# A change to a kernel

A Trainium2 kernel in Tile. Each change is traced through the code before it is run; then its result is given, and at the end why.

## The inputs

From the reference program:

~~~python
D_MODEL = 1024
BATCH = 1
SEQ = 1024
DEPTH = 1
CONV_CH = D_MODEL
CONV_WIDTH = 31
N_HEADS = 16
HEAD_DIM = 64
ATTN_DIM = N_HEADS * HEAD_DIM
DILATION_GROUPS = ((128, 1), (512, 4), (2048, 16))
ATTN_BLOCK = 128
D_FF = 2816
FFN_CONV_WIDTH = 3
EPS = 1e-6
SPLITS = (2 * CONV_CH, 2 * CONV_CH + ATTN_DIM, 2 * CONV_CH + 2 * ATTN_DIM, 2 * CONV_CH + 3 * ATTN_DIM)
IN_COLS = 2 * CONV_CH + 3 * ATTN_DIM + 2 * D_MODEL
kernel_name = "hybrid_conformer_conv_dilated_attn_block"
_drawn_inputs = setup_inputs
def setup_inputs(seed: int = 0) -> dict:
    key = jax.random.key(seed)
    ks = jax.random.split(key, 18)
    f32 = jnp.float32
    def nrm(k, shape, scale):
        return jax.random.normal(k, shape, f32) * scale
    return {
        'x': nrm(ks[0], (BATCH, SEQ, D_MODEL), 1.0),
        'norm1_g': 1.0 + nrm(ks[1], (DEPTH, D_MODEL), 0.1),
        'w_in': nrm(ks[2], (DEPTH, D_MODEL, IN_COLS), D_MODEL ** -0.5),
        'gate_b': nrm(ks[3], (DEPTH, 2 * D_MODEL), 0.02),
        'conv_w': nrm(ks[4], (DEPTH, CONV_WIDTH, CONV_CH), CONV_WIDTH ** -0.5),
        'conv_b': nrm(ks[5], (DEPTH, CONV_CH), 0.02),
        'conv_norm_g': 1.0 + nrm(ks[6], (DEPTH, CONV_CH), 0.1),
        'w_conv_out': nrm(ks[7], (DEPTH, CONV_CH, D_MODEL), CONV_CH ** -0.5),
        'q_norm_g': 1.0 + nrm(ks[8], (DEPTH, HEAD_DIM), 0.1),
        'k_norm_g': 1.0 + nrm(ks[9], (DEPTH, HEAD_DIM), 0.1),
        'w_attn_out': nrm(ks[10], (DEPTH, ATTN_DIM, D_MODEL), ATTN_DIM ** -0.5),
        'w_out': nrm(ks[11], (DEPTH, D_MODEL, D_MODEL), D_MODEL ** -0.5),
        'norm2_g': 1.0 + nrm(ks[12], (DEPTH, D_MODEL), 0.1),
        'w_up': nrm(ks[13], (DEPTH, D_MODEL, 2 * D_FF), D_MODEL ** -0.5),
        'ffn_conv_w': nrm(ks[14], (DEPTH, FFN_CONV_WIDTH, 2 * D_FF), FFN_CONV_WIDTH ** -0.5),
        'ffn_conv_b': nrm(ks[15], (DEPTH, 2 * D_FF), 0.02),
        'w_down': nrm(ks[16], (DEPTH, D_FF, D_MODEL), D_FF ** -0.5),
    }
def setup_inputs(seed=0):
    import zlib
    import numpy as np
    out = dict(_drawn_inputs(seed))
    spreads = {}
    factors = {'gate_b': 8.0, 'conv_b': 4.126, 'q_norm_g': 4.121, 'k_norm_g': 3.58, 'ffn_conv_b': 4.043}
    for name, (base, spread) in spreads.items():
        noise = np.random.default_rng([zlib.crc32(name.encode()), seed]).standard_normal(out[name].shape)
        drawn = base * np.exp(spread * noise) if base else spread * noise
        out[name] = __import__('jax').numpy.asarray(drawn.astype(out[name].dtype))
    for name, factor in factors.items():
        out[name] = (out[name] * factor).astype(out[name].dtype)
    return out
~~~

## The kernel

This version passes the check below. Parts that the changes do not touch are left out, as marked.

~~~python
from collections import deque
from contextlib import ExitStack
import numpy as np
import concourse.bass as bass
import concourse.bacc as bacc
import concourse.tile as tile
from concourse import mybir
from concourse.bass_utils import run_bass_kernel_spmd
from concourse.masks import make_identity
from concourse._compat import with_exitstack
F32 = mybir.dt.float32
F32R = mybir.dt.float32r
AF = mybir.ActivationFunctionType
ALU = mybir.AluOpType
AX = mybir.AxisListType
PSUM = bass.MemoryType.PSUM
DRAM = bass.MemoryType.DRAM
P = 128
D = 1024
T = 1024
KT = D // P
H = 16
DH = 64
DFF = 2816
FT = DFF // P
CW = 31
FW = 3
EPS = 1e-6
LAG = 2
# ... lines 30 to 38 stand in the diff
COVER = 15
C_CW = 0
C_CB = C_CW + KT * CW
C_CG = C_CB + KT
C_GB = C_CG + KT
C_FW = C_GB + 2 * KT
C_FB = C_FW + 2 * FT * FW
C_QG = C_FB + 2 * FT
C_KG = C_QG + 1
C_N = C_KG + 1
@with_exitstack
def block_kernel(ctx: ExitStack, tc: tile.TileContext, x, xT, x0, g2, pack, mask,
                 w_first, w_ch, w_qkv, w_co, w_ao, w_o, w_up, w_down, out):
    nc = tc.nc
    act, dve, pool, pe, sp = nc.scalar, nc.vector, nc.gpsimd, nc.tensor, nc.sync
    cst = ctx.enter_context(tc.tile_pool(name="cst", bufs=1))
    wp = ctx.enter_context(tc.tile_pool(name="wp", bufs=1))
    psA = ctx.enter_context(tc.tile_pool(name="psA", bufs=2, space=PSUM))
    psB = ctx.enter_context(tc.tile_pool(name="psB", bufs=4, space=PSUM))
    dr = ctx.enter_context(tc.tile_pool(name="dr", bufs=1, space=DRAM))
    def big_ps(name):
        return psA.tile([P, T], F32, tag="A", name=name)
    def bank_ps(name):
        return psB.tile([P, 512], F32, tag="B", name=name)
    pk = cst.tile([P, C_N], F32, name="pk")
    ident = cst.tile([P, P], F32, name="ident")
    ones = cst.tile([P, P], F32, name="ones")
    mhalf = cst.tile([P, 8], F32, name="mhalf")
    qkg = cst.tile([P, 1], F32, name="qkg")
    warm = cst.tile([P, 8], F32, name="warm")
    def split(hi, lo, src):
        act.activation(hi, src, AF.Copy)
        dve.tensor_tensor(out=lo, in0=src, in1=hi.bitcast(F32), op=ALU.subtract)
    def stage(src, name):
        raw = wp.tile([P, 1024], F32, tag="raw", bufs=4, name=f"raw_{name}")
        sp.dma_start(raw.rearrange("p (a b) -> p a b", a=src.shape[1]) if len(src.shape) == 3 else raw, src)
        return raw
    def wsplit(src, name):
        hi = wp.tile([P, 1024], F32R, tag="whi", bufs=4, name=f"hi_{name}")[:, : src.shape[1]]
        lo = wp.tile([P, 1024], F32R, tag="wlo", bufs=4, name=f"lo_{name}")[:, : src.shape[1]]
        split(hi, lo, src)
        return hi, lo
    def wpiece(src, name, raw=None):
        raw = stage(src, name) if raw is None else raw
        hi, lo = wsplit(raw, name)
        if len(src.shape) == 3:
            hi = hi.rearrange("p (a b) -> p a b", a=src.shape[1])
            lo = lo.rearrange("p (a b) -> p a b", a=src.shape[1])
        return hi, lo
    def rstd_of(dst, ssq, n, tmp):
        dve.tensor_scalar(tmp, ssq, 1.0 / n, EPS, op0=ALU.mult, op1=ALU.add)
        pool.tensor_tensor(out=dst, in0=tmp, in1=mhalf[:, : tmp.shape[1]], op=ALU.pow)
    def gemm_half(o, w, actT, half):
        hi, lo = w
        ah, al = actT[0][half], actT[1][half]
        for k in range(KT):
            pe.matmul(o, hi[:, k, :], ah[:, k, :], start=(k == 0), stop=False)
            pe.matmul(o, hi[:, k, :], al[:, k, :], start=False, stop=False)
            pe.matmul(o, lo[:, k, :], ah[:, k, :], start=False, stop=(k == KT - 1))
            yield
    def gemm_ch(ps, w, actT):
        for half in range(2):
            for _ in gemm_half(ps[:, half * 512 : half * 512 + 512], w, actT, half):
                pass
    def gemm_tok(ps, actT, wpieces, tt):
        half, c0 = tt // 4, (tt % 4) * P
        for k in range(KT):
            hi, lo = wpieces[k // 2]
            ah = actT[0][half][:, k, c0 : c0 + P]
            al = actT[1][half][:, k, c0 : c0 + P]
            pe.matmul(ps, ah, hi[:, k % 2, :], start=(k == 0), stop=False)
            pe.matmul(ps, ah, lo[:, k % 2, :], start=False, stop=False)
            pe.matmul(ps, al, hi[:, k % 2, :], start=False, stop=(k == KT - 1))
    def product(o, wh, wl, bh, bl, start):
        for k in range(4):
            pe.matmul(o, wh[:, k, :], bh[:, k, :], start=(start and k == 0), stop=False, skip_group_check=not start)
            pe.matmul(o, wh[:, k, :], bl[:, k, :], start=False, stop=False, skip_group_check=not start)
            end = pe.matmul(o, wl[:, k, :], bh[:, k, :], start=False, stop=(k == 3), skip_group_check=not start)
        return end
    four = lambda t: t.rearrange("p (a b) -> p a b", b=P)
    def spill(dst, src):
        sp.dma_start(dst.bitcast(F32), src.bitcast(F32))
    def fetch(dst, src):
        sp.dma_start(dst.bitcast(F32), src.bitcast(F32))
# ... lines 123 to 125 left out
    dst_ = [[dr.tile([512, 2], F32, name=f"dst{i}_{h}") for h in range(H)] for i in range(2)]
# ... lines 127 to 148 left out
    def piece_high(age=0):
        if pieces and count[2] - pieces[0][3] >= age:
            hi, lo, src, _ = pieces.popleft()
            highs.append(act.activation(hi, src, AF.Copy))
# ... lines 153 to 157 left out
    def side_steps(hT, da, firsts, seconds):
# ... lines 159 to 172 left out
        def gate(c, half):
            def go(w):
# ... lines 175 to 186 left out
                act.activation(sg, gp, AF.Copy)
                sp.dma_start(dgate[c][:, half * 512 : half * 512 + 512], sg)
                yield
            uses.append((w_ch[16 + c], f"gt{c}", go))
        def conv_out(c, half):
            def go(w):
# ... lines 193 to 200 left out
                act.activation(ya, yp, AF.Copy)
                (sp if c < 4 else act).dma_start(dya[c][:, half * 512 : half * 512 + 512], ya)
                yield
            uses.append((w_co[c], f"co{c}", go))
        for half in (1, 0):
            for c in firsts:
                gate(c, half)
        for half in range(2):
# ... lines 209 to 232 left out
    def load_split(dst, src, half, name, ks=range(0, KT, 2)):
# ... lines 234 to 249 left out
    if True:
# ... lines 251 to 261 left out
        def first_weights(k):
            for i, c in enumerate(sides(k)):
                sp.dma_start(of_piece(raw0, k)[:, c],
                             w_first[k].rearrange("p c -> (p c)").rearrange("(i p c) -> i p c", i=len(sides(k)), p=P)[i])
        for k in range(KT):
            if k:
                sp.dma_start(xk(0, k), xT[0, k])
            else:
                sp.dma_start(xt_[0][0][:, 0 : KT + 512], x0)
            first_weights(k)
        xn = [None] * 8
        def natural(tt):
            xn[tt] = t4(f"xn_{tt}") if tt > 1 else p1.tile([P, CW - 1 + T], F32, tag="apad", bufs=10, name=f"xn_{tt}")[:, 0:T]
            return sp.dma_start(xn[tt], x[tt * P : (tt + 1) * P, :])
        for tt in range(4, 8):
            natural(tt)
        for i in range(4):
            sp.dma_start(xts[1][i], xT[1, 2 * i : 2 * i + 2].rearrange("k p t -> p k t"))
# ... lines 280 to 312 left out
        def high(half, k, scale=None):
            kw = {} if scale is None else {"scale": scale}
            act.activation(hT[0][half][:, k, :], xk(half, k), AF.Copy, **kw)
# ... lines 316 to 330 left out
        def first_split(k):
            raw, hi, lo = (of_piece(t, k) for t in (raw0, *wfirst))
            for c in sides(k):
                act.activation(hi[:, c], raw[:, c], AF.Copy)
                dve.tensor_tensor(out=lo[:, c], in0=raw[:, c], in1=hi[:, c].bitcast(F32), op=ALU.subtract)
        glu0 = {}
        def pair(c, half, ks, passes, which):
            o = glu0[c, half][which]
            at = slice((2 * c + which) * P, (2 * c + which + 1) * P)
            for k in ks:
                for wa, ha in passes:
                    pe.matmul(o, of_piece(wfirst[wa], k)[:, at], hT[ha][half][:, k, :],
# ... lines 343 to 372 left out
        with tc.manual_schedule(engines={ENG.Activation, ENG.DVE, ENG.PE}):
# ... lines 374 to 376 left out
            act.activation(bias2, ones[:, 0:KT], AF.Copy)
            act.activation(ones_r, ones, AF.Copy)
# ... lines 379 to 397 left out
            with tc.issue_after(last_x.ins):
                sp.dma_start(pk, pack)
# ... lines 400 to 402 left out
            for k in range(KT):
# ... lines 404 to 409 left out
                if k % 2:
                    sp.dma_start(dh[:, k - 1 : k + 1, 512:1024], xts[1][k // 2])
# ... lines 412 to 420 left out
            act.activation(rows[0], spread0, AF.Copy)
# ... lines 422 to 426 left out
            for k in range(KT):
# ... lines 428 to 431 left out
                if k % 2:
                    sp.dma_start(dh[:, k - 1 : k + 1, 0:512], xts[0][k // 2])
# ... lines 434 to 463 left out
        def conv_branch():
# ... lines 465 to 468 left out
            for c in range(8):
# ... lines 470 to 478 left out
                act.activation(o, zo[:, 0:513], AF.Copy, scale=wo(0))
                for out_, src, w, n in ((e, ze, we, 16), (o, zo, wo, 15), (s_, z, ws, 16)):
                    size = out_.shape[1]
                    if src is zo:
# ... lines 483 to 516 left out
        def qkv_tail(ch, tt, qn):
# ... lines 518 to 523 left out
            if kind == 0:
                act.activation(qh, pt, AF.Copy, scale=qkg)
# ... lines 526 to 533 left out
        for ch in range(6):
            kind, g8 = ch % 3, ch // 3
            wpieces = [wpiece(w_qkv[kind * 2 + g8, :, 2 * j : 2 * j + 2, :], f"qkv{ch}_{j}") for j in range(4)]
            for tt in range(8):
# ... lines 538 to 540 left out
                if len(tails) > LAG:
                    t = tails.pop(0)
                    if t is not None:
                        qkv_tail(*t)
        assert all(t is None for t in tails)
# ... lines 546 to 579 left out
        def token_forms(i):
# ... lines 581 to 585 left out
            sp.dma_start(r21.bitcast(F32), dh[:, 4 + 2 * i : 6 + 2 * i, 0:512])
# ... lines 587 to 621 left out
        def head(h):
            hp, r, g8 = h // 2, (h % 2) * DH, h // 8
            q = p2.tile([P, T], F32R, tag="q", bufs=2, name=f"q_{h}")
            kh = p2.tile([P, T], F32R, tag="kh", bufs=2, name=f"kh_{h}")
            kl = p2.tile([P, T], F32R, tag="kl", bufs=2, name=f"kl_{h}")
            m = p2.tile([P, 640], F32, tag="m", bufs=2, name=f"m_{h}")
            for s in range(2):
                fetch(q[s * DH : (s + 1) * DH, :], dq[g8][s][r : r + DH, hp % 4, :])
                fetch(kh[s * DH : (s + 1) * DH, :], dk[g8][0][r : r + DH, hp % 4, :])
                fetch(kl[s * DH : (s + 1) * DH, :], dk[g8][1][r : r + DH, hp % 4, :])
            sp.dma_start(m, mask[h])
            return q, kh, kl, m
# ... lines 634 to 638 left out
        tiles = {}
# ... lines 640 to 653 left out
        def parts(n, which, name):
            src = raws[n][which] if which != "s4" else halves(raws[n][0])[1]
            if isinstance(src, list):
                hi, lo = (wp.tile([P, 1024], F32R, tag=f"w{a}", bufs=4, name=f"{a}_{name}_{n}") for a in ("hi", "lo"))
                for c, t in zip(HALVES, src):
# ... lines 659 to 668 left out
        for i, t in enumerate(raws[0][1]):
            sp.dma_start(four(t), w_ch[16 + PAIRS[0][1]][:, 4 * i : 4 * i + 4])
# ... lines 671 to 686 left out
        def begun(n):
            c11[n] = quarter(f"c11_{n}")
            act.activation(c11[n], xz[n][:, 0:512], AF.Copy)
            tt_(c11[n], xz[n][:, 512:1024], c11[n], add)
            sp.dma_start(dgate[PAIRS[n][0]][:, 0:512], c11[n])
        with tc.manual_schedule(engines=hand):
# ... lines 693 to 696 left out
            for n, (a, b) in enumerate(PAIRS):
                X = xz[n][:, 0:512]
                Y = bank_ps(f"gy_{n}")
                (sh, sl), (gh, gl) = pw[n]["s12"], pw[n]["s3"]
                inner = 0 < n < N - 1
                if n + 2 < N:
                    load(n + 2, 0)
                if n == 3:
                    p1_cm.__exit__(None, None, None)
                    p2_cm = tc.tile_pool(name="ph2", bufs=1, reuse_waits="tile")
                    p2 = p2_cm.__enter__()
                    pool2.append(p2)
                if n + 1 < N:
                    load(n + 1, 1)
                if n == 3:
                    tiles[0] = head(0)
                parts(n, "s4", "s4")
                if n == 0:
                    fourth()
                if inner:
                    parts(n + 1, 0, "v")
                product(X, sh[:, 4:8], sl[:, 4:8], *form["t2"], False)
                c12 = quarter(f"c12_{n}")
                act.activation(c12, X, AF.Copy)
                product(Y, sh[:, 0:4], sl[:, 0:4], *form["t1"], True)
                p5 = quarter(f"p5_{n}")
                act.activation(p5, Y, AF.Copy)
                if n == N - 1:
                    act.activation(warm, mhalf, AF.Exp)
                if n == 0:
                    rs8 = conv_factors()
                if n == 2:
                    for c in (2, 3, 4, 5):
                        conv_result(c)
                product(X, gh[:, 0:4], gl[:, 0:4], *b12, False)
                if n == 1:
                    conv_spread(rs8)
                tt_(p5, X, p5, add)
                sp.dma_start(dgate[b][:, 512:1024], p5)
                if n + 1 < N:
                    sums(n + 1)
                if inner:
                    xz[n + 1] = big_ps(f"gx_{n + 1}")
                    for i in range(2):
                        product(xz[n + 1][:, i * 512 : i * 512 + 512], *(t[:, 4 * i : 4 * i + 4] for t in pw[n + 1]["v"]),
                                *left[i], True)
                    parts(n + 1, 2, "s12")
                    begun(n + 1)
                    for c in {1: (0, 1), 2: (6, 7)}.get(n, ()):
                        conv_result(c)
                else:
                    product(Y, *pw[n]["s4"], *b22, False)
                    tt_(c12, Y, c12, add)
                    if n + 1 < N:
                        parts(n + 1, 2, "s12")
                product(X, gh[:, 4:8], gl[:, 4:8], *form["t4"], False)
                c21 = quarter(f"c21_{n}")
                act.activation(c21, X, AF.Copy)
                sp.dma_start(dgate[b][:, 0:512], c21)
                if inner:
                    product(Y, *pw[n]["s4"], *b22, False)
                if n + 1 < N:
                    parts(n + 1, 1, "s3")
                if inner:
                    tt_(c12, Y, c12, add)
                sp.dma_start(dgate[a][:, 512:1024], c12)
        for i in range(2):
            fetch(b12[i], db12[i])
        pT_cm.__exit__(None, None, None)
    p2b_cm = tc.tile_pool(name="ph2b", bufs=1, side="right", reuse_waits="tile")
    p2b = p2b_cm.__enter__()
    if True:
        gates = side_steps(hT, da, (), LATE)
        vals = {}
        laid = {}
        def ready2(tag, shape, dt, bufs, name):
            return laid.pop(tag) if tag in laid else p2b.tile(shape, dt, tag=tag, bufs=bufs, name=name)
        def values(h):
            v = p2b.tile([P, 8, P], F32R, tag="v", bufs=2, name=f"v_{h}")
            fetch(v, dv[h // 8].rearrange("(t p) h d -> p h t d", p=P)[:, h % 8])
            vf = p2b.tile([P, 4, P], F32R, tag="vf", bufs=2, name=f"vf_{h}")
            fetch(vf, dv[h // 8][0:512].rearrange("(j r) h d -> j h r d", r=4)[:, h % 8])
            vals[h] = v, vf
# ... lines 780 to 785 stand in the diff
        def least(pt, s, m, nm):
            dve.tensor_tensor_reduce(out=pt, in0=s, in1=m, scale=-1.0, scalar=3e38,
                                     op0=ALU.add, op1=ALU.min, accum_out=nm)
        score_banks = []
        def score(h, tiles, units):
            q, kh, kl, m = tiles
            made = []
            if not score_banks:
                pair = big_ps(f"s_{h}_{units[0]}")
                score_banks.extend((pair[:, 512:], pair[:, :512]))
            s = score_banks.pop()
            tag, size = ("pf", 512) if units == ("far",) else ("p" + "".join(map(str, units)),
                                                            sum((i + 1 - lowest(i)) * P for i in units))
# ... lines 799 to 806 stand in the diff
                    least(pt, s[:, r * P : (r + 1) * P], m[:, 512:640], own[h][:, 1, r, 0:1])
                    made.append(pts[h, "far", r])
                return made
            at = 0
            for i in units:
                ks = slice(lowest(i) * P, (i + 1) * P)
                c = slice(at, at + ks.stop - ks.start)
                at = c.stop
                scored(s[:, c], q[:, i * P : (i + 1) * P], kh[:, ks], kl[:, ks])
                st = own[h][:, 0, i - 4] if i > 3 else ready2("st", [P, 8], F32, 4, f"st_{h}_{i}")
                pts[h, i] = whole[:, c], st
                made.append((s[:, c], m[:, 512 - c.stop + c.start : 512], *pts[h, i]))
            for sc, mc, pt, st in made:
                least(pt, sc, mc, st[:, 0:1])
            return [u[2:] for u in made]
        def powers(pt, st):
            act.activation(pt, pt, AF.Exp, bias=st[:, 0:1], scale=-1.0, accum_out=st[:, 1:2])
        def times(pt, f):
            pool.tensor_scalar(pt, pt, f, 1.0, op0=ALU.mult, op1=ALU.mult)
        def share(pt, st):
            dve.reciprocal(st[:, 2:3], st[:, 1:2])
            times(pt, st[:, 2:3])
        near_of = lambda t: t.rearrange("(i p) c -> p i c", p=P)
        far_of = lambda t: t.rearrange("(j r) c -> j r c", r=4)
        own, other = {}, {}
        def statistics(h):
            own[h] = ready2("own", [P, 2, 4, 2], F32, 2, f"own_{h}")
# ... lines 834 to 840 stand in the diff
        def combine(h):
            o, t = own.pop(h), other.pop(h)
            f = ready2("both", [P, 2, 4], F32, 2, f"both_{h}")
            dve.tensor_tensor(out=f, in0=o[:, :, :, 0], in1=t[:, :, :, 0], op=ALU.subtract)
            dve.tensor_scalar(f, f, 80.0, None, op0=ALU.min)
            act.activation(f, f, AF.Exp)
            dve.tensor_tensor(out=f, in0=f, in1=t[:, :, :, 1], op=ALU.mult)
            dve.tensor_tensor(out=f, in0=f, in1=o[:, :, :, 1], op=ALU.add)
            dve.reciprocal(f, f)
            for r in range(4):
                times(pts[h, "far", r][0], f[:, 1, r : r + 1])
            for i in (7, 6, 4, 5):
                times(pts[h, i][0], f[:, 0, i - 4 : i - 3])
        FLIPS = (((0,), (1,), (2, 3), ()), (("far",), (4,), (5,), (6, 7, 3)))
        def flip(h, half, group):
            pp = bank_ps(f"pp_{h}_{half}_{group[0]}")
            ph = ready2("ph", [P, 512], F32R, 3, f"ph_{h}_{half}_{group[0]}")
            pl = ready2("pl", [P, 512], F32R, 3, f"pl_{h}_{half}_{group[0]}")
            uses = []
            def turn(n, pt):
                pe.transpose(pp[:, n * P : (n + 1) * P], pt, ident)
            if group == ("far",):
                for r in range(4):
                    turn(r, pts[h, "far", r][0])
                    uses.append((("far", r), slice(r * P, (r + 1) * P)))
                c = slice(0, 512)
            else:
                used = []
                for kt in group:
                    q0 = max(kt, 4 * half)
                    q1 = 5 if kt == 3 and half else 4 * half + 4
                    first = 0 if kt == 3 and half else 1 if kt % 4 == 3 else q0 - 4 * half
                    for n, i in enumerate(range(q0, q1)):
                        turn(first + n, pts[h, i][0][:, (kt - lowest(i)) * P : (kt - lowest(i) + 1) * P])
                    cols = slice(first * P, (first + q1 - q0) * P)
                    uses.append(((kt, slice((q0 - 4 * half) * P, (q1 - 4 * half) * P)), cols))
                    used.append(cols)
                c = slice(min(u.start for u in used), max(u.stop for u in used))
            order, runs = ((lambda t: t, lambda t: t) if group == ("far",) else
                           (by_fourth, lambda t: t.rearrange("p (i r a) -> p i r a", r=4, a=32)))
            split(runs(ph[:, c]), runs(pl[:, c]), order(pp[:, c]))
            return h, half, group, ph, pl, uses
        outs, read_out = {}, {}
        def weigh(h, half, group, ph, pl, uses):
            v, vf = vals[h]
            groups = [g for g in FLIPS[half] if g]
            if group == groups[0]:
                outs[h, half] = bank_ps(f"o_{h}_{half}")
            o = outs[h, half]
            opens, last = group == groups[0], group == groups[-1]
            for n, ((kt, cs), c) in enumerate(uses):
                w, dst, runs = ((vf[:, cs], o.rearrange("p (i r a) -> p r i a", i=4, r=4)[:, cs],
                                 lambda t: t.rearrange("p (i a) -> p i a", a=32))
                                if kt == "far" else (v[:, kt], o[:, cs], lambda t: t))
                pe.matmul(dst, w, runs(ph[:, c]), start=opens and n == 0, stop=False, skip_group_check=True)
                pe.matmul(dst, w, runs(pl[:, c]), start=False, stop=last and n == len(uses) - 1,
                          skip_group_check=True)
            return (h, half) if last else None
        def result(h, half):
            r = (h % 2) * DH
            o = outs.pop((h, half))
            cs = slice(half * 512, half * 512 + 512)
            tmp = ready2("ot", [P, 512], F32, 2, f"ot_{h}_{half}")
            read_out[h, half] = act.activation(tmp.rearrange("p (i a r) -> p i a r", i=4, r=4),
                                               o.rearrange("p (i r a) -> p i a r", i=4, r=4), AF.Copy)
            for i in range(2):
                sp.dma_start(do_[i][r : r + DH, h // 2, cs], tmp[i * DH : (i + 1) * DH, :])
        def fill(n):
            for _ in range(n):
                next(gates, None)
        hb2, o_sums, o_highs, settled_o = [], [], [], []
        def o_fetch(half, k):
            cs = slice(half * 512, half * 512 + 512)
            raw = stage(do_[0][:, k : k + 2, cs], f"o_{half}{k}").rearrange("p (a b) -> p a b", a=2)
            hi, lo = (oT[i][half][:, k : k + 2, :] for i in range(2))
            fetch(lo, do_[1][:, k : k + 2, cs])
            return raw, hi, lo
        def o_step(new):
            if o_highs:
                raw, hi, lo = o_highs.pop()
                settled_o.append(dve.tensor_tensor(out=lo, in0=raw, in1=hi.bitcast(F32), op=ALU.subtract))
            if o_sums:
                raw, hi, lo = o_sums.pop()
                act.activation(hi, raw, AF.Copy)
                o_highs.append((raw, hi, lo))
            if new:
                raw, hi, lo = new.pop(0)
                dve.tensor_tensor(out=raw, in0=raw, in1=lo.bitcast(F32), op=ALU.add)
                o_sums.append((raw, hi, lo))
        SCORES = (((3,), (2,), (1,), (0,)), (("far",), (7,), (6,), (4, 5)))
        slots = [(h, half, n) for h in range(H) for half in ((1, 0) if h < H - 1 else (0, 1)) for n in range(4)]
        pts = {}
        late, done = [], None
        for tag, n, dt, bufs in (("pf", 512, F32, 2), ("p7", 512, F32, 2), ("p6", 384, F32, 2), ("p45", 512, F32, 2),
                                 ("p3", 512, F32, 2), ("p2", 384, F32, 2), ("p1", 256, F32, 2), ("p0", 128, F32, 2),
                                 ("st", 8, F32, 4), ("ph", 512, F32R, 3), ("pl", 512, F32R, 3), ("ot", 512, F32, 2)):
            laid[tag] = ready2(tag, [P, n], dt, bufs, f"{tag}_first")
# ... lines 938 to 955 stand in the diff
                    new = score(h, tiles[h], SCORES[half][n])
                for unit in late:
                    share(*unit)
# ... lines 959 to 964 stand in the diff
                    if FLIPS[fhalf][fn]:
                        flips.append(flip(fh, fhalf, FLIPS[fhalf][fn]))
                for w in pend:
                    done = weigh(*w) or done
                pend = flips
                late = []
# ... lines 971 to 978 stand in the diff
                    late = new
                elif cur is not None and n in (0, 3):
                    give(h, 1 if n == 0 else 0)
                    take(h, 0 if n == 0 else 1)
                if at == len(slots):
                    p2_cm.__exit__(None, None, None)
                    hb2.append(ctx.enter_context(tc.tile_pool(name="hb2a", bufs=1, reuse_waits="tile")))
                    oT = [[hb2[0].tile([P, KT, 512], F32R, tag=f"hb{a}0", name=f"oT{a}0")] for a in range(2)]
# ... lines 987 to 993 stand in the diff
                piece_high(2)
            for _ in gates:
                piece_low()
                piece_high()
                o_step(heads)
    p2b_cm.__exit__(None, None, None)
    hb2.append(ctx.enter_context(tc.tile_pool(name="hb2b", bufs=1, reuse_waits="tile")))
    def hb2_tile(shape, dt, tag, name):
        return hb2[int(tag[3])].tile(shape, dt, tag=tag, name=name)
    p3_cm = tc.tile_pool(name="ph3", bufs=1, reuse_waits="tile")
    p3 = p3_cm.__enter__()
    if True:
        for a in range(2):
            oT[a].append(hb2_tile([P, KT, 512], F32R, f"hb{a}1", f"oT{a}1"))
        with tc.issue_after(settled_o[3].ins):
            ao_first = [wpiece(w_ao[c], f"ao{c}") for c in range(4)]
        for k in range(0, KT, 2):
            later = [o_fetch(1, k)]
            for _ in range(3):
                o_step(later)
        mT = hb_tiles(hb1, "mT")
        gb2 = p3.tile([P, D], F32, name="gb2")
        sp.dma_start(gb2, bass.AP(tensor=g2.tensor, offset=g2.offset, ap=[[0, P], [1, D]]))
        def merge(c, w, half, between=None):
            cs = slice(half * 512, half * 512 + 512)
            gg = p3.tile([P, 3, 512], F32, tag="e", bufs=3, name=f"gg_{c}_{half}")
            ga, gb, ya = gg[:, 0], gg[:, 1], gg[:, 2]
            sp.dma_start(ga, dgate[c][:, cs])
            sp.dma_start(gb, dgate[8 + c][:, cs])
            sp.dma_start(ya, dya[c][:, cs])
            with tc.issue_after((read_out[H - 1, 1] if c or half else highs[-2]).ins):
                act.activation(ga, ga, AF.Sigmoid, bias=pk[:, C_GB + c : C_GB + c + 1])
                act.activation(gb, gb, AF.Sigmoid, bias=pk[:, C_GB + 8 + c : C_GB + 9 + c])
            dve.tensor_tensor(out=ya, in0=ya, in1=ga, op=ALU.mult)
            yp = bank_ps(f"yb_{c}_{half}")
            for _ in gemm_half(yp, w, oT, half):
                pass
            with ExitStack() as behind:
                if between is not None:
                    between(behind)
                dve.tensor_tensor(out=gb, in0=yp, in1=gb, op=ALU.mult)
                dve.tensor_tensor(out=ya, in0=ya, in1=gb, op=ALU.add)
                hi, lo = mT[0][half][:, c, :], mT[1][half][:, c, :]
                return (act.activation(hi, ya, AF.Copy),
                        dve.tensor_tensor(out=lo, in0=ya, in1=hi.bitcast(F32), op=ALU.subtract))
        def wo_piece(j, i, behind=None):
            raw = stage(w_o[j, :, 2 * i : 2 * i + 2, :], f"wo{j}_{i}")
            hi = wp.tile([P, 1024], F32R, tag="whi", bufs=4, name=f"hi_wo{j}_{i}")
            lo = wp.tile([P, 1024], F32R, tag="wlo", bufs=4, name=f"lo_wo{j}_{i}")
            high_ = act.activation(hi, raw, AF.Copy)
            low_ = dve.tensor_tensor(out=lo, in0=raw, in1=hi.bitcast(F32), op=ALU.subtract)
            if behind is not None:
                behind.enter_context(tc.issue_after(high_.ins))
                behind.enter_context(tc.issue_after(low_.ins))
            return [t.rearrange("p (a b) -> p a b", a=2) for t in (hi, lo)]
        wo_first = []
        for c0 in (0, 4):
            ws = [wpiece(w_ao[c], f"ao{c}") for c in range(c0, c0 + 4)] if c0 else ao_first
            for half in range(2):
                for c in range(c0, c0 + 4):
                    if c < 6 or not half:
                        merge(c, ws[c - c0], half)
        wo_first += [wo_piece(0, 0), wo_piece(0, 1)]
        merge(6, ws[2], 1)
        with ExitStack() as behind:
            wo_first.append(wo_piece(0, 2, behind))
            merged = merge(7, ws[3], 1, lambda b: wo_first.append(wo_piece(0, 3, b)))
        def forms_ahead(f):
            v = stage(w_up[f], f"fv{f}")
            r = hb2_tile([P, 4, 1024], F32R, tag="hb00" if f == 2 else "hb10", name=f"formr{f}")
            if f < 2:
                g = stage(w_up[FT + f], f"fg{f}")
                t = hb2_tile([P, 4, 1024], F32R, tag=f"hb{f}1", name=f"form{f}")
            else:
                g = v
            s = r[:, 0].bitcast(F32)
            a11, a12, a21, a22 = v[:, 0:512], v[:, 512:], g[:, 0:512], g[:, 512:]
            s1, s2 = s[:, 0:512], s[:, 512:]
            tt = lambda o, a, b, op: dve.tensor_tensor(out=o, in0=a, in1=b, op=op)
            if f:
# ... lines 1074 to 1092 left out
        def transpose_raw(src, tt):
            th, c0 = tt // 4, (tt % 4) * P
            wide = big_ps(f"tq_{tt}") if tt < 6 else None
            for kh in range(2):
                ps = bank_ps(f"tq_{tt}_{kh}") if wide is None else wide[:, kh * 512 : kh * 512 + 512]
                for j in range(4):
                    pe.transpose(ps[:, j * P : (j + 1) * P], src[:, 2 * kh, j * P : (j + 1) * P], ident)
                if wide is None:
                    act.activation(raws[th][:, kh, :, c0 : c0 + P], ps.rearrange("p (a b) -> p a b", a=4), AF.Copy)
            if wide is not None:
                act.activation(raws[th][:, :, :, c0 : c0 + P], wide.rearrange("p (k a b) -> p k a b", k=2, a=4), AF.Copy)
        def split_lefts():
            for kh in range(2):
                for q in (slice(0, 2), slice(2, 4)):
                    split(lefts[kh][:, 0, q, :], lefts[kh][:, 1, q, :], raws[0][:, kh, q, :])
        def wo_tile(j, tt, wpieces):
            x2 = p3.tile([P, 3, 512], F32, tag="e", bufs=3, name=f"x2_{j}_{tt}")
            sp.dma_start(x2[:, j], x[tt * P : (tt + 1) * P, j * 512 : j * 512 + 512])
            if j == 1:
                sp.dma_start(x2[:, 0], dx2[tt][:, 0:512])
# ... lines 1113 to 1115 left out
        def wo_add(j, tt, x2, ps):
            dve.tensor_tensor(out=x2[:, j], in0=ps, in1=x2[:, j], op=ALU.add)
            sp.dma_start(dx2[tt][:, j * 512 : j * 512 + 512], x2[:, j])
# ... lines 1119 to 1181 left out
        def high(n, src, q):
            act.activation(blocks[n][:, 0, :, q], src, AF.Copy)
# ... lines 1184 to 1186 left out
        with tc.manual_schedule(engines={ENG.Activation, ENG.DVE, ENG.PE}):
# ... lines 1188 to 1237 left out
            act.activation(xc[:, 0:512], xz0[:, 0:512], AF.Copy)
# ... lines 1239 to 1267 left out
            act.activation(xc[:, 512:1024], X, AF.Copy)
            product(Y, sh[:, 0:4], sl[:, 0:4], *blk["t1"], True)
            p5 = cst.tile([P, 512], F32, tag="f2", bufs=2, name="p5_0")
            act.activation(p5, Y, AF.Copy)
# ... lines 1272 to 1285 left out
            act.activation(u0[:, 1, 0:512], X, AF.Copy)
        forms1 = [[four(t) for t in fetched(1, i, n)] for i, n in ((0, "s12_"), (2, "s3g_"))]
        ready = [None, (xz1, *forms1, [four(t) for t in fetched4(1)])]
    if True:
        def up_end(f, u):
# ... lines 1291 to 1301 left out
            sp.dma_start(dff[f], cv)
        def up_rest(f, xz, sw, gw, s4):
# ... lines 1304 to 1310 left out
            act.activation(uv[:, t0], X, AF.Copy)
            dve.tensor_tensor(out=uv[:, t0], in0=Z, in1=uv[:, t0], op=ALU.add)
            product(X, sh[:, 4:8], sl[:, 4:8], *blk["t2"], False)
            copied = act.activation(uv[:, t1], X, AF.Copy)
            product(Y, sh[:, 0:4], sl[:, 0:4], *blk["t1"], True)
            act.activation(p5, Y, AF.Copy)
# ... lines 1317 to 1322 left out
            last_u = act.activation(ug[:, t0], X, AF.Copy)
# ... lines 1324 to 1327 left out
        def wload(k, j, fs, pl):
            raw = pl.tile([P, G * 512], F32, tag="raw" if pl is wp else "wr", bufs=4,
                          name=f"wr{k}{j}_{fs[0]}")[:, : len(fs) * 512]
            sp.dma_start(raw.rearrange("p (f d) -> p f d", d=512),
# ... lines 1332 to 1334 left out
        for f in range(FT):
            if f == FT - 1:
                for a, fs in enumerate(groups[:2]):
# ... lines 1338 to 1340 left out
                    for i, k in enumerate(fs):
                        sp.dma_start(e[:, 0, i * 512 : i * 512 + 512].bitcast(F32), dff[k][:, 0:512])
# ... lines 1343 to 1359 left out
    with tc.tile_pool(name="ph5", bufs=1, reuse_waits="tile") as p5_:
# ... lines 1361 to 1364 left out
        def gload(k, half, fs, dst=None):
            raw = dst if dst is not None else p5_.tile([P, G * 512], F32, tag="gr", bufs=4, name=f"gr{k}{half}_{fs[0]}")
            for i, f in enumerate(fs):
                sp.dma_start(raw[:, i * 512 : i * 512 + 512], dff[k * HF + f][:, half * 512 : half * 512 + 512])
# ... lines 1369 to 1375 left out
        def mac(banks, g, w, nf, start, stop, only=None, cols=slice(0, 512)):
            (gh, gl), (wh, wl) = g, w
            for n in range(4) if only is None else only:
# ... lines 1379 to 1386 left out
        def residual(half, n, j):
            r = p5_.tile([P, 512], F32, tag="res", bufs=4, name=f"res_{half}_{n}_{j}")
            sp.dma_start(r, dx2[half * 4 + n][:, j * 512 : j * 512 + 512])
# ... lines 1390 to 1394 left out
        for fs in groups:
            if fs not in groups[:2]:
                w = wload(0, 0, fs, wp)
            elif fs is groups[1]:
                rs11 = [residual(0, n, 0) for n in range(4)]
            with tc.issue_after((last_u if fs is groups[-2] else copied).ins) if fs in groups[2:] else ExitStack():
                g = early.pop(0) if early else gsplit(gload(0, 0, fs), f"b11_{fs[0]}")
                first2.append((g, rooms0 if fs is groups[0] else rooms if fs is groups[1] else wsplit(w, f"a11_{fs[0]}")))
            if fs is groups[1]:
# ... lines 1404 to 1411 left out
            elif fs is not groups[0]:
                mac(X, *first2[-1], len(fs), False, fs is groups[-1])
        def emit(o, half, n, j, cols=slice(0, 512), queue=sp):
# ... lines 1415 to 1427 left out
        for fs in groups:
            s2, t2 = part("s2", fs), part("t2", fs)
            first, last = fs is groups[0], fs is groups[-1]
# ... lines 1431 to 1441 left out
        for fs in groups:
            s2, t2 = part("s2", fs), part("t2", fs)
            first, last = fs is groups[0], fs is groups[-1]
# ... lines 1445 to 1461 left out
        for fs in groups:
            s2, t2 = part("s2", fs), part("t2", fs)
            first, last = fs is groups[0], fs is groups[-1]
# ... lines 1465 to 1493 left out
        for banks, cols, queue in ((X, left, act), ([None] * 3 + [Y[0]], right, sp)):
            for i, (p2, p4, nf, last) in enumerate(ends):
                mac(banks, *p4, nf, i == 0 and cols is right, last, [3], cols)
# ... lines 1497 to 1499 left out
def _mask():
    def logs(dist, left=None):
        cnt = ((dist <= 128).astype(np.int64) + ((dist % 4 == 0) & (dist <= 512)) + (dist % 16 == 0)) * (dist >= 0)
        if left is not None:
            cnt[left] = 0
        base = np.where(cnt > 0, np.log(np.maximum(cnt, 1)), 0.0)
        slopes = 2.0 ** (-8.0 * np.arange(1, H + 1) / H)
# ... lines 1507 to 1554 left out
~~~

## The check

Each version is built for the chip and then run in the instruction-level simulator with its race detector on. The run must end, and the outputs must be finite and agree with the reference within bounds. A version can fail by a data race, a semaphore race, a deadlock, NaN or inf, wrong values, a read of memory that it has not written, or a refusal by the build. The simulator fills memory that was never written with NaN and refuses most reads of bytes that still belong to an earlier tile. Tile gives a tile its slot at its first write; tiles of one tag take their slots in the order in which the code first writes them, while other ready work may be reordered; a deadlock over slots is found when the kernel is built. The race detector takes semaphore waits and drains, with what follows from them, as order. Queue order serves between TensorE's matmuls and transposes, except in the row-tile case below; on another engine it does not order a compute instruction's write after an earlier compute instruction's read, whatever the distance. It also counts as data races, when nothing orders them, two engines on one PSUM bank and 32-partition quadrant, reads included; two matmuls from different row tiles of one tiling mode into one bank and quadrant; and two Pool instructions in which different Q7 cores both read or both write the same 16 partitions, the cores being counted from each operand's start partition. A wait on an engine's compute instruction covers its earlier compute instructions. Most reads of SBUF or PSUM bytes last written under another tensor's name are refused, padding included.

## Change 1, to the kernel above

~~~diff
--- before.py
+++ after.py
@@ -30,9 +30,9 @@
 WARM = 7
 FRONT = (1, 1, 1, 0, 0, 0, 1, 1)
 BEHIND = (1, 0, 1, 1, 1, 0, 1, 0)
-BACK = 8
-START = (2, 1, 1, 1, 0, 0, 0, 0)
-TAIL = (2, 1)
+BACK = 12
+START = (2, 1, 1, 1, 0, 1, 0, 0, 1, 1, 1, 1)
+TAIL = (1, 1)
 PLAIN = (10, 11)
 LATE = (12, 13, 14, 15)
 PAIRS = ((0, 1), (2, 3), (4, 5), (6, 7), (8, 9))
@@ -780,6 +780,13 @@
         lowest = lambda i: 0 if i < 4 else 3 if i == 4 else 4
         fourth_of = lambda t, r: t.rearrange("p (j r) -> p r j", r=4)[:, r]
         by_fourth = lambda t: t.rearrange("p (i a r) -> p i r a", r=4, a=32)
+        fars = p2b.tile([P, 3, 512], F32R, name="fars")
+        def by_residue(h):
+            views = [t.rearrange("p (j r) -> p r j", r=4) for t in (tiles[h][0][:, 512:], *(t[:, 0:512] for t in tiles[h][1:3]))]
+            outs = [fars[:, n].rearrange("p (r j) -> p r j", r=4) for n in range(3)]
+            act.activation(outs[0], views[0], AF.Copy)
+            for o, v in zip(outs[1:], views[1:]):
+                dve.tensor_copy(o, v)
         def scored(s, qs, kh, kl):
             pe.matmul(s, qs, kh, start=True, stop=False)
             pe.matmul(s, qs, kl, start=False, stop=True)
@@ -799,8 +806,7 @@
             whole = ready2(tag, [P, size], F32, 2, f"{tag}_{h}")
             if units == ("far",):
                 for r in range(4):
-                    scored(s[:, r * P : (r + 1) * P], fourth_of(q[:, 512:], r),
-                           *(fourth_of(t[:, 0:512], r) for t in (kh, kl)))
+                    scored(s[:, r * P : (r + 1) * P], *(fars[:, n, r * P : (r + 1) * P] for n in range(3)))
                 for r in range(4):
                     pt = whole[:, r * P : (r + 1) * P]
                     pts[h, "far", r] = pt, own[h][:, 1, r]
@@ -834,7 +840,7 @@
             other[h] = ready2("other", [P, 2, 4, 2], F32, 2, f"other_{h}")
         def give(h, layout):
             d = dst_[layout][h]
-            act.dma_start((near_of, far_of)[layout](d), own[h][:, layout])
+            sp.dma_start((near_of, far_of)[layout](d), own[h][:, layout])
         def take(h, layout):
             d = dst_[1 - layout][h]
             sp.dma_start(other[h][:, layout], (near_of, far_of)[layout](d))
@@ -938,18 +944,19 @@
         ENG = mybir.EngineType
         with tc.manual_schedule(engines={ENG.Activation, ENG.DVE, ENG.PE}):
             pend = []
+            by_residue(0)
             fill(1)
             for at in range(len(slots) + BACK + 1):
                 count[2] += 1
                 cur = slots[at] if at < len(slots) else None
-                front, behind = (FRONT[at % 8], BEHIND[at % 8] + (START[at] if at < 8 else 0)) if cur else TAIL
+                front, behind = (FRONT[at % 8], BEHIND[at % 8] + (START[at] if at < BACK else 0)) if cur else TAIL
                 new = []
                 if cur is not None:
                     h, half, n = cur
                     place = at % 8
                     if place == 0:
                         statistics(h)
-                    if place == 0:
+                    if place == 6:
                         values(h)
                     if place == 1 and h + 1 < H:
                         tiles[h + 1] = head(h + 1)
@@ -959,6 +966,8 @@
                 if len(pieces) > 2:
                     piece_high(2)
                 fill(front)
+                if cur is not None and place == 6 and h + 1 < H:
+                    by_residue(h + 1)
                 flips = []
                 if BACK <= at < len(slots) + BACK:
                     fh, fhalf, fn = slots[at - BACK]
@@ -971,8 +980,9 @@
                 if done is not None:
                     result(*done)
                     done = None
-                if 0 <= at - 6 < len(slots) and slots[at - 6][1:] == (1, 0):
-                    combine(slots[at - 6][0])
+                since = at - BACK + 2
+                if 0 <= since < len(slots) and slots[since][1:] == (1, 0):
+                    combine(slots[since][0])
                 for unit in new:
                     powers(*unit)
                 if cur is not None and half == 0:
@@ -987,7 +997,7 @@
                     heads = [o_fetch(0, k) for k in range(0, KT - 2, 2)]
                 if at > len(slots):
                     o_step(heads)
-                if at == len(slots) + 4:
+                if at == len(slots) + BACK - 4:
                     heads.append(o_fetch(0, KT - 2))
                 piece_low()
                 fill(behind)
~~~

### Trace

**Step 1. The hunks.**
- Constants: `BACK` goes 8 to 12, `START` gets 12 entries, `TAIL` becomes (1, 1).
- New tile `fars` [P, 3, 512] F32R, pool p2b, and `by_residue(h)`: one ACT copy and two DVE copies from `tiles[h]`.
- `score`, far branch: PE operands come from `fars` instead of strided q, kh, kl.
- `give`: the DMA moves from the act queue to sp.
- Loop: `by_residue(0)` before it, `by_residue(h + 1)` at place 6, `values(h)` at place 6 instead of 0.
- `combine` runs at `at - BACK + 2`, hence 10 slots after a far score instead of 6.
- The last `o_fetch(0, KT - 2)` runs at `len(slots) + BACK - 4` = 136 instead of 132.

**Step 2. Constants.** `len(slots)` is 16 × 8 = 128. `START[at] if at < BACK` reads indices 0 to 11 of twelve entries: in range. Trips run 0 to 140. `FRONT[at % 8]` is unaffected. `fill` uses `next(gates, None)`, so exhaustion is harmless, and the closing `for _ in gates` takes what is left.

**Step 3. `fars`: written before read, and in the right order?** The tile has 3 × 512 × 4 = 6144 bytes per partition. The space total with the other open pools cannot be formed from the printed lines. `views` rearranges 512 columns "p (j r) -> p r j" with r=4, j=128; the outputs are "p (r j) -> p r j". So columns r·128 to r·128+127 hold residue r, which is what `fourth_of(t, r)` selected. Operands 0, 1, 2 are q, kh, kl, matching `scored(s, qs, kh, kl)`. All sources and outputs are F32R in SBUF, legal for ACT and DVE.

**Step 4. `fars` with one buffer.** `by_residue(0)` precedes slot 0. For head 1 it is at slot 6, after head 0's far score at slot 0, and the far score of head 1 is at slot 8. For head 15 the copy is at slot 118; its order is half 0 first, so its far score is slot 124. Head 14's far score is slot 112. Each rewrite is later in program order than the previous matmuls, and Tile tracks that write-after-read. `tiles[h + 1]` is made at place 1, before place 6. This closes.

**Step 5. `values` at place 6.** v_h is fetched at 8h+6. Its first `weigh` follows the flip at 8h+12, so at 8h+13; the last half 0 flip is 8h+18, weighed at 8h+19. With bufs=2, v_{h+2} comes at 8h+22, after 8h+19. Head 15 fetches at 126 and is first weighed at 133. This closes.

**Step 6. `combine` and statistics.** For h < 15 the far slot is 8h, `combine` at 8h+10, the flip of far at 8h+12. `own_{h+2}` is made at 8h+16, after the pop. For head 15 the far slot is 124, `combine` at 134, half 1 flips at 136 to 139. `give` and `take` at n = 0 and 3 precede these. `give` on sp reads `own` and writes `dst_`; both are tiles under Tile's dependencies. This closes.

**Step 7. The score tiles under a lag of 12, ordinary heads.** `whole = ready2(tag, [P, size], F32, 2, ...)`: two slots per tag, one tile per head per tag. Head h's tile must have its last reader before head h+2 writes.
- p7, p6, p45: made at 8h+1 to 8h+3, last read by flip (6, 7, 3) at 8h+15. Head h+2 writes at 8h+17 to 8h+19. Free in time.
- pf: read at 8h+12, rewritten at 8h+16.
- p3: made at 8h+4. Half 0 flips (0,), (1,), (2, 3) are at 8h+16, 8h+17, 8h+18, each transposing i = 3. Head h+2 writes p3 at 8h+20. Free, with two slots to spare.

**Step 8. Does that margin of two hold at the last head?** `slots` uses `half in ((1, 0) if h < H - 1 else (0, 1))`, so head 15 scores half 0 first: slot 120 is `(3,)`, 121 `(2,)`, 122 `(1,)`, 123 `(0,)`. Head 15 takes the slot of head 13, since head 14 holds the other. Head 13 occupies slots 104 to 111, half 0 at 108 to 111. With `BACK` = 12 its half 0 flips are at 120, 121 and 122. With the former 8 they were at 116 to 118.

At 120 the code calls `score` first, and `least` on DVE is the first write of head 15's p3. Head 13's p3 is then still to be read: at 120 by group (0,), at 121 by (1,), at 122 by (2, 3). The `laid` tiles do not add a slot: `laid.pop(tag)` only hands head 0 its tile of the same two.

**Step 9. Could the write simply be delayed?** Inside `tc.manual_schedule(engines={ENG.Activation, ENG.DVE, ENG.PE})` these three engines keep the order of the code. So DVE stands at `least` of slot 120 until head 13's p3 is released, that is, until the transposes of slot 122 have run on PE.

PE: the transposes of 120 and 121 can be issued. At 121, after the flip, `for w in pend: done = weigh(*w) or done` weighs the flip of 120. Its second matmul reads `runs(pl[:, c])`. That `pl` is written in `split` by `dve.tensor_tensor(out=lo, ...)`, issued in `flip` at 120, behind the `least` of 120 on DVE. PE therefore stops at the weigh in 121, and the transposes of 122 lie behind it.

The ring: `least`(15, 3) waits for the release by the transposes at 122; these wait behind `weigh` at 121; this waits for `pl` of 120; this stands behind `least`(15, 3). No member can go first. p2 too is written before head 13's last read of it: head 15 writes it at 121, head 13's is read through 122.

**Step 10. Remaining places.** `result` of head 15's half 0 comes at 135 (flips 132 to 134, last weigh 135), before the `o_fetch(0, KT - 2)` at 136. That fetch is in order.

**Step 11. Forecast.** The riskiest new thing is not `fars` but the longer lag combined with the reversed halves of head 15 and two slots per tag. Because slots are granted by release, the early rewrite should not appear as a race or stale data but as a slot cycle over p3, found when the kernel is built. It holds on every schedule, since DVE and PE follow the code's order. The unprinted space total is only a possible rival. The expected result is a deadlock.

Verdict before the run: it deadlocks (chance of passing: 4 in 100).

### Result

The version deadlocked.

~~~text
DeadlockException: Deadlock detected!
Tile v_15_8583 (needed by I-8584, InstDMACopy from kernel.py::122) is waiting for a slot of tag 'v' of pool 'ph2b' (bufs=2); all of that tag's slots are held by v_13_8107, v_14_8348.
Tile p3_15_8409 (needed by I-8413, InstCustomDveAnt from kernel.py::794) is waiting for a slot of tag 'p3' of pool 'ph2b' (bufs=2); all of that tag's slots are held by p3_13_8063, p3_14_8304.
If the tiles on a line above must be live at the same time, raise bufs= for their tag or give some of them another tag.
  line 1561, in kernel: with tile.TileContext(nc, schedule_with_timeline_sim=True) as tc:
~~~

## Trying a fix

Steps 8 and 9 found this fault. The message's p3_15_8409 at I-8413, with p3_13_8063 and p3_14_8304 holding bufs=2, is their ring; v_15_8583 only waits behind it. Mirroring head 15's half 0 scores matches the order in which head 13's tiles retire, without more space.

~~~diff
--- before.py
+++ after.py
@@ -961,5 +961,5 @@
                     if place == 1 and h + 1 < H:
                         tiles[h + 1] = head(h + 1)
-                    new = score(h, tiles[h], SCORES[half][n])
+                    new = score(h, tiles[h], SCORES[half][3 - n if h == H - 1 and half == 0 else n])
                 for unit in late:
                     share(*unit)
~~~

Head 15 now first writes p0, p1, p2, p3 at 120 to 123. Head 13's last transposes of them are at 120, 121, 122, 122. In a shared slot `least` waits for transposes that need only DVE work from earlier slots, so no ring forms. Flip order, `BACK`, buffer counts and space stay as they were. A later fault that the deadlock hid remains the risk; a pass is likely. Chance of passing: 80 in 100.

The patched version passed the check.

The pass confirms that mirroring head 15's half 0 scores breaks the ring over `p3` and lets `v` through; the space total with `fars` fits. The patched version was not run on a chip. It cures the fault and keeps the whole change. What it gives up is slack: at 120, 121 and 122 the first write shares its slot with head 13's last transposes of that tag. That no ring forms there rests partly on left-out lines: `fill(front)` stands before those transposes in the code, and what its work needs is not printed. The pass bears it out.

## Why change 1 failed

The rule is that, with two slots per tag and a fixed order on DVE and PE, a head's first write must not stand in front of work that the last read of the head two before it needs. It comes from `bufs`, from `tc.manual_schedule` and from the message. Before the change, `BACK = 8` put head 13's half 0 flips at 116 to 118, ahead of every half 0 score of head 15, reversed halves included.

On a chip. The build stops while the instructions are being ordered, so no program exists and nothing reaches a chip.

The trace in hindsight. Steps 8 and 9 decided it, and they hold. The recounts agree, among them the ordinary p3 rewrite at 8h+20 against a last read at 8h+18.

The exact place where PE stops, "the weigh in 121", partly rests on left-out `fill` work; the message does not name it. The p2 overlap is arithmetic that the message does not name either; in the patched version head 15 first writes p2 at 122, in the slot of its last read. Step 5 closed `v` in program order, and the pass bears out that its line in the message was a consequence. The patched version keeps `fars`, and its build shows that the space left open in step 3 fits.

To carry over. When the lag between producing and consuming tiles grows in a manually ordered loop, recompute, for each tag, the last read of a tile against the first write of the tile that takes its slot (for a tag with one tile per head here, `bufs` tiles later), separately for any iteration whose order differs from the others.
